# A change to a kernel

A Trainium2 kernel in raw Bass. Each change is traced through the code before it is run; then its result is given, and at the end why.

## The inputs

From the reference program:

~~~python
D_MODEL = 1024
BATCH = 1
SEQ = 256
DEPTH = 2
DEC_BATCH = 8
DEC_SEQ = 1
PAST_LEN = 2048
PAGE_SIZE = 128
N_MIXERS = 2
N_A_LAYERS = (DEPTH + 1) // 2
N_B_LAYERS = DEPTH // 2
CHUNK = 128
GMLP_WIDTH = D_MODEL
GMLP_GROUPS = 8
GMLP_GROUP_DIM = GMLP_WIDTH // GMLP_GROUPS
CONV_WIDTH = 31
CONV_STATE = CONV_WIDTH - 1
N_MEM = 256
XATTN_HEADS = 4
XATTN_HEAD_DIM = D_MODEL // XATTN_HEADS
FFN_DIM = 2816
N_EXPERTS = 8
TOP_K = 2
EXPERT_DIM = 3584
RMS_EPS = 1e-6
LN_EPS = 1e-5
kernel_name = "hybrid_gmlp_conformer_xattn_moe_step"
_drawn_inputs = setup_inputs
def setup_inputs(seed: int = 0) -> dict:
    key = jax.random.key(seed)
    ks = iter(jax.random.split(key, 40))
    def nrm(shape, scale):
        return jax.random.normal(next(ks), shape, jnp.float32) * scale
    def gain(shape):
        return 1.0 + nrm(shape, 0.05)
    d = D_MODEL
    return {
        "x_prompt": nrm((BATCH, SEQ, d), 1.0),
        "x_sample": nrm((DEC_BATCH, DEC_SEQ, d), 1.0),
        "mem_prompt": nrm((BATCH, N_MEM, d), 1.0),
        "cache_mem_k": nrm((DEPTH, DEC_BATCH, N_MEM, XATTN_HEADS, XATTN_HEAD_DIM), 1.0),
        "cache_mem_v": nrm((DEPTH, DEC_BATCH, N_MEM, XATTN_HEADS, XATTN_HEAD_DIM), 1.0),
        "state_conv": nrm((N_B_LAYERS, DEC_BATCH, CONV_STATE, d), 0.5),
        "norm_mix": gain((DEPTH, d)),
        "norm_xattn": gain((DEPTH, d)),
        "norm_ffn": gain((DEPTH, d)),
        "norm_mem": gain((DEPTH, d)),
        "norm_final": gain((d,)),
        "w_xq": nrm((DEPTH, d, d), d ** -0.5),
        "w_xk": nrm((DEPTH, d, d), d ** -0.5),
        "w_xv": nrm((DEPTH, d, d), d ** -0.5),
        "w_xo": nrm((DEPTH, d, d), d ** -0.5),
        "a_w_in": nrm((N_A_LAYERS, d, 2 * GMLP_WIDTH), d ** -0.5),
        "a_ln_g": gain((N_A_LAYERS, GMLP_WIDTH)),
        "a_ln_b": nrm((N_A_LAYERS, GMLP_WIDTH), 0.02),
        "a_w_s": nrm((N_A_LAYERS, GMLP_GROUPS, CHUNK, CHUNK), CHUNK ** -0.5),
        "a_b_s": 1.0 + nrm((N_A_LAYERS, GMLP_GROUPS, CHUNK), 0.1),
        "a_w_out": nrm((N_A_LAYERS, GMLP_WIDTH, d), GMLP_WIDTH ** -0.5),
        "b_w_pw1": nrm((N_B_LAYERS, d, 2 * d), d ** -0.5),
        "b_w_dw": nrm((N_B_LAYERS, CONV_WIDTH, d), CONV_WIDTH ** -0.5),
        "b_b_dw": nrm((N_B_LAYERS, d), 0.02),
        "b_ln_g": gain((N_B_LAYERS, d)),
        "b_ln_b": nrm((N_B_LAYERS, d), 0.02),
        "b_w_pw2": nrm((N_B_LAYERS, d, d), d ** -0.5),
        "ffn_w_gate": nrm((N_A_LAYERS, d, FFN_DIM), d ** -0.5),
        "ffn_w_up": nrm((N_A_LAYERS, d, FFN_DIM), d ** -0.5),
        "ffn_w_down": nrm((N_A_LAYERS, FFN_DIM, d), FFN_DIM ** -0.5),
        "moe_w_router": nrm((N_B_LAYERS, d, N_EXPERTS), d ** -0.5),
        "moe_w_gate": nrm((N_B_LAYERS, N_EXPERTS, d, EXPERT_DIM), d ** -0.5),
        "moe_w_up": nrm((N_B_LAYERS, N_EXPERTS, d, EXPERT_DIM), d ** -0.5),
        "moe_w_down": nrm((N_B_LAYERS, N_EXPERTS, EXPERT_DIM, d), EXPERT_DIM ** -0.5),
    }
def setup_inputs(seed=0):
    import zlib
    import numpy as np
    out = dict(_drawn_inputs(seed))
    spreads = {}
    factors = {'norm_xattn': 2.901, 'a_ln_b': 2.883}
    for name, (base, spread) in spreads.items():
        noise = np.random.default_rng([zlib.crc32(name.encode()), seed]).standard_normal(out[name].shape)
        drawn = base * np.exp(spread * noise) if base else spread * noise
        out[name] = __import__('jax').numpy.asarray(drawn.astype(out[name].dtype))
    for name, factor in factors.items():
        out[name] = (out[name] * factor).astype(out[name].dtype)
    return out
~~~

## The kernel

This version passes the check below. Parts that the changes do not touch are left out, as marked.

~~~python
from contextlib import ExitStack
import concourse.bass as bass
from concourse import mybir
F32 = mybir.dt.float32
F32R = mybir.dt.float32r
I32 = mybir.dt.int32
ALU = mybir.AluOpType
ACT = mybir.ActivationFunctionType
AX = mybir.AxisListType
P = 128
D = 1024
KT = D // P
TP = 256
TS = 8
T = TP + TS
MEM = 256
HEADS = 4
HD = D // HEADS
CHUNK = 128
TAPS = 31
STATE = TAPS - 1
FFN = 2816
FT = FFN // P
EXPERTS = 8
EDIM = 3584
RMS_EPS = 1e-6
LN_EPS = 1e-5
SCALE = float(HD) ** -0.5
RAW = 6
SPLIT = 3
PIECE = 2048
PC = 256
(V_MEM, V_MIX, V_XATT, V_FFN, V_ALNG, V_ALNB, V_BDW, V_BLNG, V_BLNB, V_DW) = (0, 2, 4, 6, 8, 9, 10, 11, 12, 13)
NV = V_DW + TAPS
PE_CONV = (5, 6, 7)
# ... lines 36 to 42 stand in the diff
        for k in range(4):
            out.append((k, j))
        if j >= 3:
            out.append((4, j - 3))
        if j >= SHARED + 5:
            out.append((5, j - 5))
    for j in range(TAPS - 5, TAPS):
        if j >= TAPS - 3:
            out.append((4, j))
        out.append((5, j))
    return out
CONV = conv_units()
EARLY = 4
PE_UNITS = [(k, j) for k in PE_CONV for j in range(PE_TAPS[k])]
def pe_share(o):
    return PE_UNITS[len(PE_UNITS) * o // 8:len(PE_UNITS) * (o + 1) // 8]
EC = 512
CH = EDIM // EC
CAP = 128
# ... lines 62 to 93 left out
        groups.append(g)
    return out, groups, first
PIECES, GROUP, FIRST = dense_pieces()
ND = len(PIECES)
assert ND % RAW == 0 and ND % SPLIT == 0
EP = []
for _c in range(CH):
    EP += [("g", _c, 0), ("g", _c, 1), ("u", _c, 0), ("u", _c, 1)]
    if _c:
        EP += [("d", _c - 1, 0), ("d", _c - 1, 1)]
EP += [("d", CH - 1, 0), ("d", CH - 1, 1)]
NE = len(EP)
assert NE % RAW == 0 and NE % SPLIT == 0
OPEN = 4
TURN = [(0, p) for p in range(OPEN, NE - 2)] + [(1, p) for p in range(OPEN)] + [(0, NE - 2), (0, NE - 1)]
LAST_TURN = [(0, p) for p in range(OPEN, NE)]
PAIRS = 2 * T
ROWS = (P, P, TS)
# ... lines 112 to 118 stand in the diff
    + [("rms_ffn0", 1), ("rms_mix1", 1), ("state_t", 4), ("pconv", len(PE_CONV)), ("ln_a1", 1), ("k_tok1", 4), ("ln_b1", 1), ("c_tok", 4)]
    + [(n + "1", c) for n, c in _ATT] + [("ya", 3), ("route", 1), ("yb", 3), ("pos", 2)]
):
    AUX[_name] = _n
    _n += _count
def job_no(name, j=0):
    kind = name[:-1]
# ... lines 126 to 132 stand in the diff
READ = {n: (KT - 1) * i for i, n in enumerate(["a_out", "o0", "pw2"])}
XN = {n: 8 * i for i, n in enumerate(["mix0", "mixed", "conv"])}
SQ = {n: i + 1 for i, n in enumerate(["mix0", "in_v", "xatt0", "ffn0", "mix1", "xatt1"])}
class Own:
    def __init__(self, eng, chain):
        self.eng, self.chain, self.count, self.waited = eng, chain, 0, 0
    def __call__(self, ins):
        self.count += 1
        return ins.then_inc(self.chain, 1)
    def settle(self, lag=0):
        self.until(self.count - lag)
    def until(self, count):
        if count > self.waited:
            self.waited = count
            self.eng.wait_ge(self.chain, count)
def build_step(nc, ctx, a, out):
    place = [-(-nc.sbuf_base // 32) * 32]
    def at(name, shape, dt, off=None):
# ... lines 151 to 153 left out
        if off is None:
            off = place[0]
            place[0] += -(-size // 32) * 32
        assert off % 32 == 0 and off + size <= nc.sbuf_usable_end, (name, off + size, nc.sbuf_usable_end)
        return nc.alloc_sbuf_tensor_at(name, shape, dt, offset=off)
    def sem(name):
        return ctx.enter_context(nc.semaphore(name))
    raw = at("raw", [P, RAW, PIECE], F32)
    whi = at("whi", [P, SPLIT, PIECE], F32R)
    wlo = at("wlo", [P, SPLIT, PIECE], F32R)
# ... lines 164 to 166 left out
    stat_off = place[0]
    stat = at("stat", [P, 3, T], F32)
    sprob = at("sprob", [P, 2, TS * HEADS], F32)
    pick = at("pick", [P, TS, TS], F32)
# ... lines 171 to 174 left out
    b_off = place[0]
# ... lines 176 to 178 left out
    sq_off = place[0]
    sq = at("sq", [P, KT, T], F32)
    c_off = place[0]
    memT = at("memT", [P, KT, MEM], F32)
    kT = at("kT", [P, KT, MEM], F32)
    vm = at("vm", [P, 2, D], F32)
    e_off = place[0]
# ... lines 186 to 200 left out
    pT = at("pT", [P, 2, HEADS, TP], F32, e_off + 8448)
    qs = at("qs", [TS, D], F32, e_off + 16640)
    kv = at("kv", [P, 3, 2, D], F32, e_off + 20736)
    va = at("va", [P, 2, D], F32, e_off)
    vb = at("vb", [P, 2, D], F32, c_off + 8192)
    vc = at("vc", [P, 2, D], F32, sq_off)
    dq = at("dq", [P, 4, 4, P], F32, e_off + 8448)
    sc = at("sc", [P, 2, TS * HEADS], F32, e_off + 45312)
    att = at("att", [P, 64], F32, e_off + 45568)
    psm = at("psm", [TS * HEADS, MEM], F32, e_off + 45824)
    pr = at("pr", [P, 2, HEADS, MEM], F32, sq_off)
# ... lines 212 to 255 left out
    landed = [sem(f"raw{i}_landed") for i in range(RAW)]
    hi_done, lo_done, piece_done, tile0_done = sem("hi_done"), sem("lo_done"), sem("piece_done"), sem("tile0_done")
    evac = [sem(f"bank{i}_evac") for i in range(4)]
    aux_ready = sem("aux_ready")
    aux_free = [sem(f"aux{i}_free") for i in range(4)]
    act_own, dve_own, pool_own = sem("act_own"), sem("dve_own"), sem("pool_own")
    x_done, xn_done, xh_done, xoh_done, osh_done, mh_done, m_done, sq_done = (
        sem(n) for n in ("x_done", "xn_done", "xh_done", "xoh_done", "osh_done", "mh_done", "m_done", "sq_done"))
    consts, ld_x, ld_rows, ld_ws, ld_misc, ld_state, ld_wr, ld_grow = (
        sem(n) for n in ("consts", "ld_x", "ld_rows", "ld_ws", "ld_misc", "ld_state", "ld_wr", "ld_grow"))
    ld_gain = sem("ld_gain")
    ld_mem = [sem(f"ld_mem{m}") for m in range(2)]
    kv_in = [sem(f"kv{i}_in") for i in range(3)]
    mem_sum, mem_root, mem_n, ws_masked, kst_out, vm_out, stored, eps_set = (
        sem(n) for n in ("mem_sum", "mem_root", "mem_n", "ws_masked", "kst_out", "vm_out", "stored", "eps_set"))
    ah_done, a_done, lnsq_done, lnv_done, conv_done, nmax_done, p_done, snmax_done, sp_done, vused, pad_done = (
        sem(n) for n in ("ah_done", "a_done", "lnsq_done", "lnv_done", "conv_done", "nmax_done", "p_done", "snmax_done",
                         "sp_done", "vused", "pad_done"))
    gate_gap, gate_exp, mask_done, flag_ready, moe_const = (
        sem(n) for n in ("gate_gap", "gate_exp", "mask_done", "flag_ready", "moe_const"))
    t_ready, xt_ready, idx_ready, sca_ready, prep_ready = (
        sem(n) for n in ("t_ready", "xt_ready", "idx_ready", "sca_ready", "prep_ready"))
    tok_stored, xn_ready, xg_in, idx_done, ot_done, scattered, ot_free, zeroed, yl_in, part_added = (
        sem(n) for n in ("tok_stored", "xn_ready", "xg_in", "idx_done", "ot_done", "scattered", "ot_free", "zeroed", "yl_in",
                         "part_added"))
    silu_done, hTh_done, xeh_done, oeh_done = (sem(n) for n in ("silu_done", "hTh_done", "xeh_done", "oeh_done"))
# ... lines 282 to 289 stand in the diff
    y_stored, taps_done = sem("y_stored"), sem("taps_done")
    x_read = sem("x_read")
    fin_start, fin_sum, fin_root, fin_done = (sem(n) for n in ("fin_start", "fin_sum", "fin_root", "fin_done"))
    def by_row_tiles(w):
        return w.rearrange("(t p) n -> p t n", p=P)
    W = {"a_in": by_row_tiles(a["a_w_in"][0]), "a_out": by_row_tiles(a["a_w_out"][0]),
         "gate": by_row_tiles(a["ffn_w_gate"][0]), "up": by_row_tiles(a["ffn_w_up"][0]),
         "down": by_row_tiles(a["ffn_w_down"][0]), "pw1": by_row_tiles(a["b_w_pw1"][0]),
         "pw2": by_row_tiles(a["b_w_pw2"][0])}
    for i in range(2):
        for n in "qkvo":
            W[f"x{n}{i}"] = by_row_tiles(a[f"w_x{n}"][i])
    moe = {"g": a["moe_w_gate"].rearrange("o e (t p) n -> p (o e t) n", p=P),
           "u": a["moe_w_up"].rearrange("o e (t p) n -> p (o e t) n", p=P),
           "d": a["moe_w_down"].rearrange("o e (t p) n -> p (o e t) n", p=P)}
    def moe_source(e, p):
        kind, c, half = EP[p]
        if kind == "d":
            return moe["d"][:, bass.ds(e * (EDIM // P) + 4 * c, 4), half * EC:(half + 1) * EC]
        return moe[kind][:, bass.ds(e * KT + 4 * half, 4), c * EC:(c + 1) * EC]
    def place_no(ps, e, i):
        return ND + ps * (EXPERTS * NE) + e * NE + OPEN + i
    def chunk(ps, e, c):
        return 2 + 7 * EXPERTS * ps + 7 * e + c
    def parts_rows(x):
        return x[0:2 * TP, :].rearrange("(t p k) d -> p t k d", p=P, k=2)
    def tile_ready(n, o):
        return (tile0_done, GROUP[n] + 1) if o == 0 else (piece_done, n + 1)
    def tile_out(n, o):
        return evac[2 * (GROUP[n] % 2) + o], GROUP[n] // 2 + 1
    def stage_out(stage, count):
        return tile_out(FIRST[stage] + count - 1, 1)
    def ring_slot(r):
        return kv[:, r % 3, :, :], (kv_in[r % 3], 16 * (r // 3 + 1))
    def key_slot(i, r):
        return ring_slot(12 * i + r)
# ... lines 326 to 333 stand in the diff
        return tile_out(FIRST[stage] + (k // 2 + 1) * (count // 4) - 1, k % 2)
    def job_out(name, j=0):
        n = job_no(name, j)
        return aux_free[n % 4], n // 4 + 1
    def job_bank(name, j=0):
        return bank[4 + job_no(name, j) % 4]
    def piece_bank(n, o):
        return bank[2 * (GROUP[n] % 2) + o]
    block = ctx.enter_context(nc.Block())
    @block.sync
    def _(sp):
        for m in range(2):
            sp.dma_start(mem_in[:, m, :], a["mem_prompt"][0, m * P:(m + 1) * P, :]).then_inc(ld_mem[m], 16)
        for n, (w, k0, nk, c0, _, _) in enumerate(PIECES):
            if n == 2:
                sp.dma_start(x_in[:, 0:2, :], a["x_prompt"][0].rearrange("(m p) d -> p m d", p=P)).then_inc(ld_x, 16)
                sp.dma_start(x_in[0:TS, 2, :], a["x_sample"].rearrange("b s d -> (b s) d")).then_inc(ld_x, 16)
                sp.dma_start(ws_in[:, :, :], a["a_w_s"][0].rearrange("g t s -> t g s")).then_inc(ld_ws, 16)
            if n >= RAW:
# ... lines 353 to 360 left out
        def run_pass(ps):
            for p in range(OPEN):
                load(ps, 0, p - OPEN, 0, p)
            if isinstance(ps, int) and ps == 0:
                for e in range(EXPERTS - 1):
                    for i, (de, p) in enumerate(TURN):
                        load(ps, e, i, de, p)
            else:
                with sp.Fori(0, EXPERTS - 1) as e:
                    for i, (de, p) in enumerate(TURN):
                        load(ps, e, i, de, p)
        def end_pass(ps):
            for i, (de, p) in enumerate(LAST_TURN):
# ... lines 374 to 393 left out
    def _(pool):
# ... lines 395 to 408 left out
        def store_memory(i, stage):
            pool.wait_ge(*stage_out(f"v{i}", 4))
            pool.dma_start(out["v"][i, 0].rearrange("(m p) h d -> p m (h d)", p=P), vm[:, :, :]).then_inc(vm_out, 16)
            pool.wait_ge(*job_out(f"k_tok{i}", 3))
            pool.dma_start(out["k"][i, 0].rearrange("(m p) h d -> p m (h d)", p=P), stage[:, :, :]).then_inc(kst_out, 16)
        def load_caches(i):
            for r in range(8):
                h, half = r // 2, r % 2
                if r >= 3:
                    pool.wait_ge(*keys_free(i, r - 3))
                dst, (loaded, _) = key_slot(i, r)
                pool.dma_start(dst.rearrange("p m d -> p (m d)").rearrange("p (s m d) -> p s m d", s=4, m=2),
                               a["cache_mem_k"][i, 4 * half:4 * half + 4, :, h, :].rearrange("s (m p) d -> p s m d", p=P))\
                    .then_inc(loaded, 16)
            for s in VALUES:
                if s < 3:
                    pool.wait_ge(*keys_free(i, s + 5))
                elif s < 5:
                    pool.wait_ge(dq_done, 16 * (i + 1))
# ... lines 428 to 438 stand in the diff
        pool.wait_ge(*job_out("v_smp", 1))
        pool.dma_start(out["chunk"].rearrange("l b s d -> (l b s) d"), vs_out[:, :]).then_inc(stored, 16)
        pool.wait_ge(kst_out, 16)
        pool.wait_ge(stored, 16)
        pool.wait_ge(x_done, XW["mixed"] + 8)
        load_caches(0)
        pool.wait_ge(x_done, XW["att0"] + 8)
        own(pool.memset(zeros[:, :, :], 0.0))
        own.settle()
        for t in range(2):
            pool.dma_start(parts_rows(parts_dram)[:, t, :, :], zeros[:, :, :]).then_inc(zeroed, 16)
        pool.dma_start(parts_dram[2 * TP:PAIRS, :].rearrange("(p k) d -> p k d", k=2), zeros[0:TS, :, :]).then_inc(zeroed, 16)
        pool.wait_ge(zeroed, 48)
        pool.wait_ge(piece_done, FIRST["pw1"])
        pool.memset(ce[:, :, 0:STATE], 0.0).then_inc(pad_done, 1)
        for half in range(2):
            src = a["state_conv"][0, 4 * half:4 * half + 4].rearrange("s j d -> (s j) d")
            pool.dma_start(st_in[:, half, :], src).then_inc(ld_state, 16)
# ... lines 457 to 468 left out
        pool.wait_ge(vm_out, 32)
# ... lines 470 to 534 left out
    def _(pe):
        def aux(name, j=0):
            n = job_no(name, j)
            if n >= 4:
                pe.wait_ge(aux_free[n % 4], n // 4)
            return bank[4 + n % 4]
        def product(stage, count, hi, lo, ready=None, tokens_stationary=False, start=0, post=None):
            last_read = FIRST[stage] + 3 if stage in READ else None
            for n in range(FIRST[stage] + start, FIRST[stage] + start + count):
                _, k0, nk, _, opens, closes = PIECES[n]
                g = GROUP[n]
                pe.wait_ge(lo_done, n + 1)
                for o in range(2):
# ... lines 548 to 550 left out
                    for k in range(nk):
                        if ready is not None and n == FIRST[stage] and o == 0:
                            pe.wait_ge(ready[0], ready[1] + k + 1)
                        w_hi = whi[:, n % SPLIT, k * PC:(k + 1) * PC]
                        w_lo = wlo[:, n % SPLIT, k * PC:(k + 1) * PC]
# ... lines 556 to 576 left out
        def channel_sum(job, src, waits, order=range(KT)):
            y = aux(job)
# ... lines 579 to 585 left out
        def turn(dst, src, rows_):
            return pe.transpose(dst, src, ident[0:rows_, 0:rows_])
        pe.wait_ge(consts, 2)
        pe.wait_ge(ld_gain, 16)
        turn(aux("gain")[:, 0:2 * KT], rows[0:2 * KT, 0, :], 2 * KT).then_inc(aux_ready, 1)
        pe.wait_ge(mem_n, 2)
        for j in range(4):
            y = aux("mem_t", j)
# ... lines 594 to 602 left out
        y = aux("vec")
        for t in range(3):
            n_rows = min(P, NV * KT - t * P)
            mm = turn(y[:, t * P:t * P + n_rows], rows[0:n_rows, t, :], n_rows)
        mm.then_inc(aux_ready, 1)
        pe.wait_ge(ld_x, 32)
        for k in range(KT):
            y = aux("x_t", k)
            for m in range(2):
                turn(y[:, m * P:(m + 1) * P], x_in[:, m, k * P:(k + 1) * P], P)
            turn(y[:, TP:T], x_in[0:TS, 2, k * P:(k + 1) * P], TS).then_inc(aux_ready, 1)
        pe.wait_ge(ld_ws, 16)
        for j in range(2):
            y = aux("ws_t", j)
            for gg in range(4):
                mm = turn(y[:, gg * P:(gg + 1) * P], ws_in[:, 4 * j + gg, :], P)
            mm.then_inc(aux_ready, 1)
        pe.matmul(aux("ws_0")[:, 0:KT], ones[0:1, :], ws_in[0:1, :, 0], start=True, stop=True).then_inc(aux_ready, 1)
        conv_bank = {}
        def conv_share(n):
            for k, j in pe_share(n - FIRST["k1"]):
                u = PE_UNITS.index((k, j))
                if j == 0:
                    pe.wait_ge(glu_done, KT)
                    conv_bank[k] = aux("pconv", PE_CONV.index(k))
# ... lines 628 to 631 left out
        def keys_turned(i):
            pe.wait_ge(*stage_out(f"k{i}", 4))
            for j in range(4):
                y = aux(f"k_tok{i}", j)
                m, half = j // 2, j % 2
                for kk in range(4):
                    mm = turn(y[:, kk * P:(kk + 1) * P], kT[:, 4 * half + kk, m * P:(m + 1) * P], P)
# ... lines 639 to 650 left out
        def samples_turned():
            for j in range(2):
                y = aux("v_smp", j)
                for kk in range(4):
                    mm = turn(y[0:TS, kk * P:(kk + 1) * P], vT[:, 4 * j + kk, TP:T], P)
                mm.then_inc(aux_ready, 1)
        for j in range(4):
            y = aux("v_tok", j)
            c, half = j % 2, j // 2
            pe.wait_ge(lnv_done, 4 * half + 4)
            for kk in range(4):
                mm = turn(y[:, kk * P:(kk + 1) * P], vT[:, 4 * half + kk, c * CHUNK:(c + 1) * CHUNK], P)
# ... lines 663 to 666 left out
        for j in range(4):
            y = aux("mixed", j)
# ... lines 669 to 681 left out
        def attention(i):
            def spread(h):
                for jj in range(4):
                    j = 4 * h + jj
                    y = aux(f"q_bc{i}", j)
                    pe.wait_ge(dq_done, 16 * i + j + 1)
                    pe.matmul(y[:, :], ones[:, :], dq[:, jj, :, :].rearrange("p b n -> p (b n)"),
                              start=True, stop=True).then_inc(aux_ready, 1)
            def scores(j):
                y = aux(f"scores{i}", j)
# ... lines 692 to 700 left out
            for h in range(HEADS - 1):
                product(f"q{i}", 1, x_hi, x_lo, start=h + 1)
                spread(h)
            pe.wait_ge(*tile_out(FIRST[f"q{i}"] + 1, 1))
            scores(0)
            scores(1)
            pe.wait_ge(*stage_out(f"q{i}", 4))
            scores(2)
            scores(3)
            spread(HEADS - 1)
            for j in range(4):
                tt, mt = j // 2, j % 2
                y = aux(f"p_t{i}", j)
                pe.wait_ge(p_done, 4 * i + tt + 3)
                for h in range(HEADS):
                    mm = turn(y[:, h * P:(h + 1) * P], pr[:, tt, h, mt * P:(mt + 1) * P], P)
                mm.then_inc(aux_ready, 1)
            pe.wait_ge(*job_out(f"q_bc{i}", 15))
            y = aux(f"s_t{i}")
            for mt in range(2):
# ... lines 721 to 727 stand in the diff
                    for mt in range(2):
# ... lines 729 to 751 stand in the diff
            for k in range(KT):
                mm = turn(y[:, k * TS:(k + 1) * TS], qs[:, k * P:(k + 1) * P], TS)
            mm.then_inc(aux_ready, 1)
            if i == 0:
                product("o0", 4, x_hi, x_lo, (x_done, XW["att0"]))
        attention(0)
        normed_product("gate_up", 22, "ffn0")
        for start in range(3):
            pe.wait_ge(a_done, min(FT, KT * (start + 1)))
            product("down", 1, ah[:, :, :], al[:, :, :], start=start)
        product("down", 9, ah[:, :, :], al[:, :, :], start=3)
        normed_product("pw1", 8, "mix1")
        pe.wait_ge(ld_state, 32)
        for j in range(4):
            y = aux("state_t", j)
            half, kq = j // 2, j % 2
            for kk in range(4):
                mm = turn(y[:, kk * 120:(kk + 1) * 120], st_in[:, half, (4 * kq + kk) * P:(4 * kq + kk + 1) * P], 4 * STATE)
# ... lines 770 to 776 left out
        for j in range(4):
            y = aux("c_tok", j)
            for kk in range(4):
                k = 4 * (j % 2) + kk
                if j < 2:
                    mm = turn(y[0:STATE, kk * P:(kk + 1) * P], ce[:, k, TP:TP + STATE], P)
                else:
                    mm = turn(y[0:TS, kk * P:(kk + 1) * P], se[:, k, :, STATE], P)
# ... lines 785 to 788 left out
        def residual_turned(name, half):
            for tt, n_rows in TT:
                y = aux(name, tt)
                for kk in range(4):
                    k = 4 * half + kk
                    pe.wait_ge(*residual_out("o1", 4, k))
                    mm = turn(y[0:n_rows, kk * P:(kk + 1) * P], hT[:, k, tt * P:tt * P + n_rows], P)
# ... lines 796 to 807 left out
        route = aux("route")
# ... lines 809 to 815 left out
        y = aux("pos", 0)
# ... lines 817 to 823 left out
        y = aux("pos", 1)
# ... lines 825 to 837 left out
        def tokens_turned(ps, e, half, dst=XB):
# ... lines 839 to 841 left out
            for k in range(4):
                mm = turn(dst[:, k * P:(k + 1) * P], xg[:, (4 * half + k) * P:(4 * half + k + 1) * P], P)
# ... lines 844 to 855 left out
        def transposes(ps, e, c, side):
            pe.wait_ge(h_done, chunk(ps, e, c) + 1)
            pe.wait_ge(hTl_done, chunk(ps, e, c))
            for k in range(4):
                mm = turn(TB[:, k * P:(k + 1) * P], hb[:, side, k * P:(k + 1) * P], P)
            mm.then_inc(t_ready, 1)
        def piece(ps, e, i, de, p, slot, last=False):
# ... lines 863 to 878 left out
            if half == 0:
# ... lines 880 to 883 left out
                elif kind == "u":
# ... lines 885 to 889 left out
            elif opens and kind == "g":
                pe.wait_ge(xel_done, 2 * (8 * ps + x) + 2)
            y = {"g": G[side], "u": U[side], "d": ACC[half]}[kind]
            n = (OPEN + i) % SPLIT
# ... lines 894 to 906 left out
        def expert(ps, e, slot):
            for i, (de, p) in enumerate(TURN):
                piece(ps, e, i, de, p, slot)
        def last_expert(ps):
            e = EXPERTS - 1
            for i, (de, p) in enumerate(LAST_TURN):
                piece(ps, e, i, de, p, e % 2, last=True)
            for j, dst in enumerate((XB, TB, ACC[0], ACC[1], G[1], U[1])):
# ... lines 915 to 950 left out
    def _(act):
# ... lines 952 to 954 left out
        def split(n):
            act.wait_ge(landed[n % RAW], 16 * (n // RAW + 1))
            if n >= SPLIT:
                act.wait_ge(piece_done, n - SPLIT + 1)
            w = width(n)
            act.activation(whi[:, n % SPLIT, 0:w], raw[:, n % RAW, 0:w], ACT.Copy).then_inc(hi_done, 1)
        def pieces(stage, count, post=None, start=0, tail=None):
            for n in range(FIRST[stage] + start, FIRST[stage] + start + count):
                if post is not None:
                    post(n)
                if tail is not None and n == FIRST[stage] + start + count - 1:
                    tail()
                split(n + SPLIT)
        def job_copy(name, j, dst, rows_=P, cols=512):
            act.wait_ge(aux_ready, job_no(name, j) + 1)
            act.activation(dst, job_bank(name, j)[0:rows_, 0:cols], ACT.Copy).then_inc(job_out(name, j)[0], 1)
        def root(job, slot, eps):
            act.wait_ge(aux_ready, AUX[job] + 1)
# ... lines 973 to 978 left out
        def residual_hi(row, before, count, after):
            for k in range(KT):
                if before in READ and k < KT - 1:
                    act.wait_ge(x_read, READ[before] + k + 1)
                elif before in READ:
                    act.wait_ge(piece_done, FIRST[after])
                act.wait_ge(*residual_out(before, count, k))
                act.activation(xh[:, k, :], hT[:, k, :], ACT.Copy, scale=vecs[:, k, row:row + 1]).then_inc(xh_done, 1)
        def normed_pieces(stage, count, tag, post=None):
            pieces(stage, 1)
            root("rms_" + tag, 0, eps_r)
            if post is not None:
                post(FIRST[stage])
# ... lines 992 to 1010 left out
        split(0)
        act.wait_ge(*job_out("gain"))
        for k in range(KT):
            act.wait_ge(aux_ready, AUX["mem_t"] + k // 2 + 1)
            act.activation(mh[:, k, :], job_bank("mem_t", k // 2)[:, (k % 2) * MEM:(k % 2 + 1) * MEM], ACT.Copy,
                           scale=vecs[:, k, V_MEM:V_MEM + 1]).then_inc(mh_done, 1)
        split(1)
# ... lines 1018 to 1020 left out
        split(2)
# ... lines 1022 to 1026 left out
        def values(i):
            def post(n):
                for o in range(2):
                    act.wait_ge(*tile_ready(n, o))
                    c = PIECES[n][3]
                    act.activation(vm[:, o, c:c + PC], piece_bank(n, o)[:, 0:PC], ACT.Copy).then_inc(tile_out(n, o)[0], 1)
# ... lines 1033 to 1038 left out
        act.wait_ge(piece_done, FIRST["in_v"])
# ... lines 1040 to 1059 left out
        gelu_u(FIRST["in_u"] + 3)
        feed("mixed")
        split(FIRST["in_u"] + 3 + SPLIT)
        def samples_out(n):
            if n == FIRST["a_out"]:
# ... lines 1065 to 1067 left out
        def attention(i):
            def spread_rows(n):
                h = n - FIRST[f"q{i}"]
                if h == 0:
                    act.wait_ge(qs_done, 2 * (i + 1))
                else:
                    act.wait_ge(*tile_out(n, 1))
                for jj in range(4):
                    j = 4 * h + jj
                    if h > 0:
                        act.wait_ge(aux_ready, job_no(f"q_bc{i}", j - 4) + 1)
# ... lines 1079 to 1082 left out
                    ins.then_inc(dq_done, 1)
            normed_pieces(f"q{i}", 1, f"xatt{i}", spread_rows)
            for h in range(1, HEADS):
                pieces(f"q{i}", 1, start=h)
                spread_rows(FIRST[f"q{i}"] + h)
# ... lines 1088 to 1101 left out
                                         scale=att[:, 24 + 4 * tt + h:25 + 4 * tt + h])
                ins.then_inc(p_done, 1)
            for j in range(3):
                exponent(j)
            divide(0)
            exponent(3)
            for j in range(1, 4):
                divide(j)
            for j in range(4):
                job_copy(f"p_t{i}", j, pT[:, j % 2, :, (j // 2) * P:(j // 2 + 1) * P])
            act.wait_ge(snmax_done, i + 1)
            n32 = TS * HEADS
            act.activation(psm[:, :], job_bank(f"s_t{i}")[0:n32, 0:MEM], ACT.Exp, bias=att[0:n32, 33:34], scale=SCALE,
                           accum_out=att[0:n32, 34:35]).then_inc(job_out(f"s_t{i}")[0], 1)
            def scaled_values(first, last):
                for s in VALUES[first:last]:
                    place, loaded = value_slot(i, s)
                    act.wait_ge(*loaded)
                    for h in range(HEADS):
# ... lines 1121 to 1135 stand in the diff
        pieces("o0", 4, tail=lambda: residual_hi(V_FFN, "o0", 4, "gate_up"))
        def gated(func, split_h):
            def post(n):
                c = (n - FIRST["gate_up" if split_h else "pw1"]) // 2
                gate = (n - FIRST["gate_up"]) % 2 == 0
                for o in range(2):
                    slot = 2 * (c % 2) + o
                    if gate:
                        act.wait_ge(*tile_out(n, o))
                        act.activation(sg[:, slot, :], sg[:, slot, :], func).then_inc(gate_done, 1)
                    elif split_h:
                        act.wait_ge(af_done, 2 * c + o + 1)
                        act.activation(ah[:, 2 * c + o, :], af[:, slot, :], ACT.Copy).then_inc(ah_done, 1)
            return post
        normed_pieces("gate_up", 22, "ffn0", gated(ACT.Silu, True))
        pieces("down", 12, tail=lambda: residual_hi(V_MIX + 1, "down", 12, "pw1"))
        glu_gate = gated(ACT.Sigmoid, False)
        def diag_free(u):
            k, j = PE_UNITS[u]
            q = PE_CONV.index(k)
            return (aux_ready, AUX["pconv"] + q + 1) if j == PE_TAPS[k] - 1 else (diag_used, u - q + 1)
        def diags(n):
            for k, j in pe_share(n - FIRST["k1"]):
# ... lines 1159 to 1163 left out
                if j == PE_TAPS[k] - 1:
                    q = PE_CONV.index(k)
                    act.wait_ge(aux_ready, AUX["pconv"] + q + 1)
                    act.activation(cv[:, k, 0:TP], job_bank("pconv", q)[:, 0:TP], ACT.Identity,
                                   bias=vecs[:, k, V_BDW:V_BDW + 1]).then_inc(job_out("pconv", q)[0], 1)
        def memory_first(n):
            if n == FIRST["k1"] - 1:
                act.wait_ge(piece_done, FIRST["k1"])
# ... lines 1172 to 1174 left out
        for j in range(4):
            half, kq = j // 2, j % 2
            act.wait_ge(aux_ready, AUX["state_t"] + j + 1)
# ... lines 1178 to 1186 left out
        act.wait_ge(vm_out, 16)
# ... lines 1188 to 1210 left out
        def squares(name, half):
            for tt, n_rows in enumerate(ROWS):
# ... lines 1213 to 1217 left out
        for tt, n_rows in enumerate(ROWS):
# ... lines 1219 to 1225 left out
        def split_moe(ps, e, i):
            n = OPEN + i
            act.wait_ge(landed[n % RAW], 16 * (ND // RAW + ps * (EXPERTS * NE // RAW) + e * (NE // RAW) + n // RAW + 1))
            act.wait_ge(piece_done, place_no(ps, e, i) - SPLIT + 1)
            act.activation(whi[:, n % SPLIT, :], raw[:, n % RAW, :], ACT.Copy).then_inc(hi_done, 1)
# ... lines 1231 to 1237 left out
        def piece(ps, e, i, de, p, slot, last=False):
# ... lines 1239 to 1251 left out
            if not last or i + SPLIT < len(LAST_TURN):
                split_moe(ps, e, i + SPLIT)
        def expert(ps, e, slot):
            for i, (de, p) in enumerate(TURN):
# ... lines 1256 to 1260 left out
        def last_expert(ps):
            e = EXPERTS - 1
            for i, (de, p) in enumerate(LAST_TURN):
# ... lines 1264 to 1271 left out
        def run_pass(ps):
            if not (isinstance(ps, int) and ps == 0):
                for n in range(SPLIT):
# ... lines 1275 to 1287 left out
        def finish(added):
            for tt, n_rows in enumerate(ROWS):
# ... lines 1290 to 1309 left out
    def _(dve):
# ... lines 1311 to 1313 left out
        def split(n):
            dve.wait_ge(hi_done, n + 1)
            w = width(n)
            dve.tensor_tensor(wlo[:, n % SPLIT, 0:w], raw[:, n % RAW, 0:w], whi[:, n % SPLIT, 0:w].bitcast(F32),
                              ALU.subtract).then_inc(lo_done, 1)
        def pieces(stage, count, post=None, start=0, tail=None):
            for n in range(FIRST[stage] + start, FIRST[stage] + start + count):
                if post is not None:
                    post(n)
                if tail is not None and n == FIRST[stage] + start + count - 1:
                    tail(n)
                split(n + SPLIT)
        def job_copy(name, j, dst, rows_=P, cols=512):
            dve.wait_ge(aux_ready, job_no(name, j) + 1)
# ... lines 1328 to 1335 left out
        def add_residual(n):
            if not PIECES[n][5]:
                return
            if n == ND - 1:
                for tt, n_rows in enumerate(ROWS):
# ... lines 1341 to 1346 left out
            if f < KT - 1 and n < FIRST["o1"]:
# ... lines 1348 to 1379 left out
        def residual_pieces(stage, count, row, tag):
            pieces(stage, count, lambda n: add_residual(n) if n < FIRST[stage] + count - 1 else None, tail=residual_lo(row, tag))
# ... lines 1382 to 1417 left out
        def layer_norm_a(job, x):
            dve.wait_ge(aux_ready, AUX[job] + 1)
# ... lines 1420 to 1438 left out
        own(dve.memset(pick[:, :, :], 0.0))
        own.settle()
        own(dve.memset(pick[:, :, :].rearrange("p s t -> p (s t)")[:, 0:TS * TS:TS + 1], 1.0))
# ... lines 1442 to 1447 left out
        dve.wait_ge(aux_ready, AUX["gain"] + 1)
# ... lines 1449 to 1456 left out
        split(0)
# ... lines 1458 to 1463 left out
        split(1)
        dve.wait_ge(aux_ready, AUX["vec"] + 1)
# ... lines 1466 to 1472 left out
        split(2)
# ... lines 1474 to 1481 left out
        def add_v(n):
            o = n - FIRST["in_v"]
# ... lines 1484 to 1507 left out
        for j in range(5):
            if j < 4:
                dve.wait_ge(aux_ready, AUX["mixed"] + j + 1)
# ... lines 1511 to 1523 left out
        split(FIRST["in_u"] + 3 + SPLIT)
        residual_pieces("a_out", 4, V_XATT, "xatt0")
        def attention(i):
# ... lines 1527 to 1531 left out
            def sample_scores(h, first=0, last=4):
                for quarter in range(first, last):
                    half, jj = quarter // 2, quarter % 2
                    keys, loaded = key_slot(i, 2 * h + half)
                    keys = keys.rearrange("p m d -> p (m d)").rearrange("p (s m d) -> p s m d", s=4, m=2)
                    dve.wait_ge(*loaded)
                    j = 4 * h + 2 * half + jj
                    dve.wait_ge(aux_ready, job_no(f"q_bc{i}", j) + 1)
                    for s2 in range(2):
                        s = 4 * half + 2 * jj + s2
                        for mt in range(2):
                            k = keys[:, 2 * jj + s2, mt, :]
                            ins = dve.tensor_tensor_reduce(k, k, job_bank(f"q_bc{i}", j)[:, s2 * HD:(s2 + 1) * HD],
                                                           1.0, 0.0, ALU.mult, ALU.add,
                                                           sc[:, mt, s * HEADS + h:s * HEADS + h + 1])
                    ins.then_inc(job_out(f"q_bc{i}", j)[0], 1)
            def largest(j):
                hh, tt = j // 2, j % 2
                c = 4 * tt + 2 * hh
                dve.wait_ge(aux_ready, job_no(f"scores{i}", j) + 1)
# ... lines 1552 to 1555 left out
            n = FIRST[f"q{i}"]
# ... lines 1557 to 1561 left out
            for o in range(2):
                dve.wait_ge(*tile_ready(n, o))
                dve.tensor_tensor(qT[:, o, TP:T], piece_bank(n, o)[:, TP:T], stat[:, 1, TP:T], ALU.mult).then_inc(qs_done, 1)
# ... lines 1565 to 1567 left out
            for h in range(HEADS):
                n = FIRST[f"q{i}"] + h
# ... lines 1570 to 1573 left out
                if h < HEADS - 1:
                    split(n + SPLIT)
# ... lines 1576 to 1585 left out
            sample_scores(HEADS - 1, 0, 1)
            inverse_sum(2)
            inverse_sum(3)
            sample_scores(HEADS - 1, 1)
            n32 = TS * HEADS
            dve.wait_ge(aux_ready, AUX[f"s_t{i}"] + 1)
            own(dve.tensor_reduce(att[0:n32, 32:33], job_bank(f"s_t{i}")[0:n32, 0:MEM], AX.X, ALU.max))
            own.settle()
            dve.tensor_scalar(att[0:n32, 33:34], att[0:n32, 32:33], -SCALE, None, ALU.mult).then_inc(snmax_done, 1)
            dve.wait_ge(*job_out(f"s_t{i}"))
            own(dve.reciprocal(att[0:n32, 35:36], att[0:n32, 34:35]))
            own.settle()
            dve.tensor_scalar(psm[:, :], psm[:, :], att[0:n32, 35:36], None, ALU.mult).then_inc(sp_done, 1)
            dve.wait_ge(aux_ready, AUX[f"ps_t{i}"] + 1)
            for mt in range(2):
                ins = dve.tensor_copy(sprob[:, mt, :], job_bank(f"ps_t{i}")[:, mt * n32:(mt + 1) * n32])
            ins.then_inc(job_out(f"ps_t{i}")[0], 1)
            def weighted_values(first, last):
                for m in range(first, last):
                    s = VALUES[m]
                    place, _ = value_slot(i, s)
                    dve.wait_ge(v_scaled, TS * i + m + 1)
                    for h in range(HEADS):
                        v = place[:, :, h * HD:(h + 1) * HD]
                        ins = dve.scalar_tensor_tensor(out=v[:, 0, :], in0=v[:, 1, :], scalar=sprob[:, 1, s * HEADS + h:s * HEADS + h + 1],
# ... lines 1611 to 1629 stand in the diff
            for o in range(2):
                dve.wait_ge(*tile_ready(n, o))
                dve.tensor_tensor(dst[:, 2 * (c % 2) + o, :], piece_bank(n, o)[:, 0:T], stat[:, 1, :], ALU.mult)\
                    .then_inc(tile_out(n, o)[0], 1)
        def gated(n):
            c = (n - FIRST["gate_up"]) // 2
            if (n - FIRST["gate_up"]) % 2 == 0:
                if c >= 2:
                    dve.wait_ge(af_done, 2 * c - 2)
                scaled_out(n, c, sg)
                return
            if c >= 2:
                dve.wait_ge(a_done, 2 * c - 2)
            scaled_out(n, c, af)
            for o in range(2):
                slot = 2 * (c % 2) + o
                dve.wait_ge(gate_done, 2 * c + o + 1)
                dve.wait_ge(*tile_out(n, o))
                dve.tensor_tensor(af[:, slot, :], sg[:, slot, :], af[:, slot, :], ALU.mult).then_inc(af_done, 1)
# ... lines 1649 to 1655 left out
        def glu(n):
            c = (n - FIRST["pw1"]) // 2
            if (n - FIRST["pw1"]) % 2 == 0:
# ... lines 1659 to 1683 left out
        def glu_post(n):
            if n == FIRST["k1"] - 1:
                memory_lo(1, xh, xl, x_done)
            glu(n)
            o = n - FIRST["pw1"]
# ... lines 1689 to 1702 left out
        def with_conv(n):
            o, left = n - FIRST["k1"], len(CONV) - 5 * EARLY
# ... lines 1705 to 1725 left out
        dve.wait_ge(aux_ready, AUX["route"] + 1)
# ... lines 1727 to 1755 left out
        split(ND - 1 + SPLIT)
# ... lines 1757 to 1764 left out
        dve.wait_ge(aux_ready, AUX["pos"] + 1)
# ... lines 1766 to 1775 left out
        def split_moe(ps, e, i):
            n = OPEN + i
            dve.wait_ge(hi_done, place_no(ps, e, i) + 1)
            dve.tensor_tensor(wlo[:, n % SPLIT, :], raw[:, n % RAW, :], whi[:, n % SPLIT, :].bitcast(F32),
                              ALU.subtract).then_inc(lo_done, 1)
        def build_sf(column):
            for tt, n_rows in enumerate(ROWS):
# ... lines 1783 to 1811 left out
        def gates():
            dve.wait_ge(aux_ready, AUX["pos"] + 2)
# ... lines 1814 to 1837 left out
        def piece(ps, e, i, de, p, slot, last=False):
# ... lines 1839 to 1850 left out
            if kind == "g" and half == 0 and de == 0 and not opens:
# ... lines 1852 to 1856 left out
                elif c == 1:
                    build_sf(e + 1)
                elif c == 3:
                    slots_out(ps, e + 1, 1 - slot)
                elif c == 4:
                    tokens_normed(ps, e + 1, 1 - slot)
                elif c in (5, 6):
                    tokens_lo(ps, e + 1, c - 5, 1 - slot)
            if not last or i + SPLIT < len(LAST_TURN):
                split_moe(ps, e, i + SPLIT)
        def expert(ps, e, slot):
            for i, (de, p) in enumerate(TURN):
                piece(ps, e, i, de, p, slot)
        def last_expert(ps):
            e = EXPERTS - 1
            for i, (de, p) in enumerate(LAST_TURN):
# ... lines 1873 to 1879 left out
            for j, src in enumerate((XB, TB, ACC[0], ACC[1], G[1], U[1])):
# ... lines 1881 to 1884 left out
        def run_pass(ps):
            if not (isinstance(ps, int) and ps == 0):
# ... lines 1887 to 1890 left out
                for n in range(SPLIT):
# ... lines 1892 to 1914 left out
        def finish(added):
            dve.wait_ge(y_added, added + 6)
            dve.wait_ge(ld_grow, 16)
            for tt, n_rows in enumerate(ROWS):
# ... lines 1919 to 1941 left out
_OUT = [("y", (1, TP, D)), ("ys", (TS, 1, D)), ("k", (2, 1, MEM, HEADS, HD)), ("v", (2, 1, MEM, HEADS, HD)),
        ("conv_p", (1, 1, STATE, D)), ("conv_s", (1, TS, STATE, D)), ("chunk", (1, TS, 1, D))]
def kernel(**inputs):
# ... lines 1945 to 1957 left out
    return tuple(r.results[0]["out_" + name] for name, _ in _OUT)
~~~

## The check

Each version is built for the chip and then run in the instruction-level simulator with its race detector on. The run must end, and the outputs must be finite and agree with the reference within bounds. A version can fail by a data race, a semaphore race, a deadlock, NaN or inf, wrong values, a read of memory that it has not written, or a refusal by the build. The simulator fills memory that was never written with NaN and refuses most reads of bytes that still belong to an earlier tile.

## Change 1, to the kernel above

~~~diff
--- before.py
+++ after.py
@@ -36,7 +36,7 @@
 SHARED = 11
 PE_TAPS = {5: SHARED, 6: TAPS, 7: TAPS}
 DIAGS = 8
-VALUES = (0, 3, 4, 1, 2, 5, 6, 7)
+VALUES = (0, 3, 4, 1, 2, 5, 7, 6)
 def conv_units():
     out = []
     for j in range(TAPS):
@@ -112,7 +112,7 @@
 SCATTER = ((0, 0), (1, 0), (2, 0), (0, 1), (1, 1), (2, 1))
 AUX, _n = {}, 0
 _ATT = [("rms_xatt", 1), ("q_bc", 12), ("scores", 4), ("q_bd", 4), ("p_t", 4), ("s_t", 1), ("o_a", 1), ("ps_t", 1),
-        ("o_b", 3), ("s_o", 2), ("os_t", 1)]
+        ("o_b", 2), ("s_o", 2), ("o_c", 1), ("os_t", 1)]
 for _name, _count in (
     [("gain", 1), ("mem_t", 4), ("vec", 1), ("x_t", 8), ("ws_t", 2), ("ws_0", 1), ("rms_mix0", 1), ("k_tok0", 4), ("ln_a0", 1), ("ln_b0", 1),
      ("v_tok", 4), ("mixed", 4), ("v_smp", 2)] + [(n + "0", c) for n, c in _ATT]
@@ -126,7 +126,7 @@
     if kind == "q_bc" and j >= 12:
         return AUX["q_bd" + name[-1]] + j - 12
     if kind == "o_t":
-        return AUX["o_b" + name[-1]] + j - 1 if j else AUX["o_a" + name[-1]]
+        return AUX[("o_a", "o_b", "o_b", "o_c")[j] + name[-1]] + (j == 2)
     return AUX[name] + j
 XW = {n: 8 * i for i, n in enumerate(["mix0", "mixed", "xatt0", "att0", "ffn0", "mix1", "mem1", "conv", "xatt1", "att1"])}
 FEED = {n: 8 * i for i, n in enumerate(["mix0", "mixed", "xatt0", "ffn0", "mix1", "conv", "xatt1"])}
@@ -282,8 +282,8 @@
     h_done, hTl_done, xel_done, oel_done, y_added, sf_built, prep_done, pos_moved = (
         sem(n) for n in ("h_done", "hTl_done", "xel_done", "oel_done", "y_added", "sf_built", "prep_done", "pos_moved"))
     ld_frow, wr_scaled, tok_sum, tok_root = (sem(n) for n in ("ld_frow", "wr_scaled", "tok_sum", "tok_root"))
-    v_scaled, v_summed, va_in, vb_in, vc_in, vd_in, dq_done, qs_done = (
-        sem(n) for n in ("v_scaled", "v_summed", "va_in", "vb_in", "vc_in", "vd_in", "dq_done", "qs_done"))
+    v_scaled, v_summed, va_in, vb_in, vc_in, dq_done, qs_done = (
+        sem(n) for n in ("v_scaled", "v_summed", "va_in", "vb_in", "vc_in", "dq_done", "qs_done"))
     samples_done, lnx_done, rsum_done, lnm_done = sem("samples_done"), sem("lnx_done"), sem("rsum_done"), sem("lnm_done")
     gate_done, af_done, glu_done, diag_done, diag_used = (
         sem(n) for n in ("gate_done", "af_done", "glu_done", "diag_done", "diag_used"))
@@ -326,8 +326,10 @@
     def keys_free(i, r):
         return job_out(f"q_bc{i}", 4 * (r // 2) + 2 * (r % 2) + 1)
     def value_slot(i, s):
-        if 3 <= s <= 6:
-            place, loaded = ((va, va_in), (vb, vb_in), (vc, vc_in), (vm, vd_in))[s - 3]
+        if s in (3, 6):
+            return va[:, :, :], (va_in, 16 * (2 * i + s // 3))
+        if s in (4, 5):
+            place, loaded = ((vb, vb_in), (vc, vc_in))[s - 4]
             return place[:, :, :], (loaded, 16 * (i + 1))
         return ring_slot(12 * i + 8 + (0, 1, 2, 7).index(s))
     def residual_out(stage, count, k):
@@ -428,11 +430,8 @@
                     pool.wait_ge(aux_ready, job_no(f"scores{i}", 3) + 1)
                 elif s == 5:
                     pool.wait_ge(aux_ready, job_no(f"p_t{i}", 3) + 1)
-                elif s == 6:
-                    pool.wait_ge(vm_out, 16 * (i + 1))
-                    pool.wait_ge(aux_ready, job_no(f"o_t{i}", 3) + 1)
                 else:
-                    pool.wait_ge(vused, (TS - 1) * i + 1)
+                    pool.wait_ge(vused, (TS - 1) * i + (1 if s == 7 else 2))
                 dst, (loaded, _) = value_slot(i, s)
                 pool.dma_start(dst, a["cache_mem_v"][i, s].rearrange("(m p) h d -> p m (h d)", p=P)).then_inc(loaded, 16)
         store_memory(0, kst)
@@ -721,7 +720,7 @@
                 mm = turn(y[0:TS * HEADS, mt * P:(mt + 1) * P], sc[:, mt, :], P)
             mm.then_inc(aux_ready, 1)
             pe.wait_ge(*job_out(f"p_t{i}", 3))
-            for j in range(4):
+            def outputs(j):
                 y = aux(f"o_t{i}", j)
                 for ff in range(2):
                     f = 2 * j + ff
@@ -729,23 +728,27 @@
                         mm = pe.matmul(y[:, ff * TP:(ff + 1) * TP], vm[:, mt, f * P:(f + 1) * P], pT[:, mt, f // 2, :],
                                        start=(ff == 0 and mt == 0), stop=(mt == 1), skip_group_check=True)
                 mm.then_inc(aux_ready, 1)
-                if j == 0:
-                    y = aux(f"ps_t{i}")
-                    pe.wait_ge(sp_done, i + 1)
-                    for mt in range(2):
-                        mm = turn(y[:, mt * 32:(mt + 1) * 32], psm[:, mt * P:(mt + 1) * P], TS * HEADS)
-                    mm.then_inc(aux_ready, 1)
-            y = [aux(f"s_o{i}", 0), aux(f"s_o{i}", 1)]
-            for m, s in enumerate(VALUES):
-                v, _ = value_slot(i, s)
-                pe.wait_ge(v_summed, TS * i + m + 1)
-                for c in range(2):
-                    mm = pe.matmul(y[c][0:TS, :], pick[:, s, :], v[:, 0, c * 512:(c + 1) * 512],
-                                   start=(m == 0), stop=(m == TS - 1))
-                    if m == TS - 1:
-                        mm.then_inc(aux_ready, 1)
-                if m < TS - 1:
-                    mm.then_inc(vused, 1)
+            def sample_sums(y):
+                for m, s in enumerate(VALUES):
+                    v, _ = value_slot(i, s)
+                    pe.wait_ge(v_summed, TS * i + m + 1)
+                    for c in range(2):
+                        mm = pe.matmul(y[c][0:TS, :], pick[:, s, :], v[:, 0, c * 512:(c + 1) * 512],
+                                       start=(m == 0), stop=(m == TS - 1))
+                        if m == TS - 1:
+                            mm.then_inc(aux_ready, 1)
+                    if m < TS - 1:
+                        mm.then_inc(vused, 1)
+            outputs(0)
+            y = aux(f"ps_t{i}")
+            pe.wait_ge(sp_done, i + 1)
+            for mt in range(2):
+                mm = turn(y[:, mt * 32:(mt + 1) * 32], psm[:, mt * P:(mt + 1) * P], TS * HEADS)
+            mm.then_inc(aux_ready, 1)
+            outputs(1)
+            outputs(2)
+            sample_sums([aux(f"s_o{i}", 0), aux(f"s_o{i}", 1)])
+            outputs(3)
             y = aux(f"os_t{i}")
             pe.wait_ge(*job_out(f"s_o{i}", 0))
             pe.wait_ge(*job_out(f"s_o{i}", 1))
@@ -1121,15 +1124,18 @@
                         v = place[:, 0, h * HD:(h + 1) * HD]
                         ins = act.activation(v, v, ACT.Copy, scale=sprob[:, 0, s * HEADS + h:s * HEADS + h + 1])
                     ins.then_inc(v_scaled, 1)
-            for j in range(4):
+            def outputs_hi(j):
                 act.wait_ge(aux_ready, job_no(f"o_t{i}", j) + 1)
                 act.activation(xh[:, 2 * j:2 * j + 2, 0:TP],
                                job_bank(f"o_t{i}", j)[:, :].rearrange("p (f t) -> p f t", f=2), ACT.Copy).then_inc(xoh_done, 1)
+            for j in range(3):
+                outputs_hi(j)
                 if j == 0:
                     act.wait_ge(*job_out(f"ps_t{i}"))
                 scaled_values(j, j + 1)
-            scaled_values(4, TS)
+            scaled_values(3, TS)
             job_copy(f"s_o{i}", 1, qs[:, 512:D], TS)
+            outputs_hi(3)
             act.wait_ge(*job_out(f"os_t{i}"))
             act.activation(xh[:, :, TP:T], os8[:, :, :], ACT.Copy).then_inc(osh_done, 1)
         attention(0)
@@ -1611,19 +1617,22 @@
                                                        in1=v[:, 0, :], op0=ALU.mult, op1=ALU.add)
                     ins.then_inc(v_summed, 1)
             dve.wait_ge(*job_out(f"ps_t{i}"))
-            for j in range(4):
+            def outputs_lo(j):
                 dve.wait_ge(xoh_done, 4 * i + j + 1)
                 dve.tensor_tensor(xl[:, 2 * j:2 * j + 2, 0:TP], job_bank(f"o_t{i}", j)[:, :].rearrange("p (f t) -> p f t", f=2),
                                   xh[:, 2 * j:2 * j + 2, 0:TP].bitcast(F32), ALU.subtract).then_inc(job_out(f"o_t{i}", j)[0], 1)
+            for j in range(3):
+                outputs_lo(j)
                 weighted_values(j, j + 1)
-            split(FIRST[f"q{i}"] + HEADS - 1 + SPLIT)
-            weighted_values(4, TS)
+            weighted_values(3, TS)
             job_copy(f"s_o{i}", 0, qs[:, 0:512], TS)
             job_copy(f"os_t{i}", 0, os8[:, :, :].rearrange("p k s -> p (k s)"), P, KT * TS)
+            outputs_lo(3)
             dve.wait_ge(osh_done, i + 1)
             dve.wait_ge(*job_out(f"o_t{i}", 3))
             for k in range(KT):
                 dve.tensor_tensor(xl[:, k, TP:T], os8[:, k, :], xh[:, k, TP:T].bitcast(F32), ALU.subtract).then_inc(x_done, 1)
+            split(FIRST[f"q{i}"] + HEADS - 1 + SPLIT)
         attention(0)
         residual_pieces("o0", 4, V_FFN, "ffn0")
         def scaled_out(n, c, dst):
~~~

### Trace

1. The hunks in order.
 - `VALUES` ends in 7, 6 instead of 6, 7.
 - `_ATT`: `("o_b", 3), ("s_o", 2)` becomes `("o_b", 2), ("s_o", 2), ("o_c", 1)`, which alters PSUM job numbers and banks.
 - `job_no` maps "o_t" j=0..3 to o_a, o_b, o_b+1, o_c.
 - Semaphore `vd_in` is dropped.
 - `value_slot`: value 6 moves from `vm` to `va`, and `va_in` counts two loads per layer.
 - Pool: value 6 no longer waits on `vm_out` and o_t 3. It waits on `vused`.
 - PE: the sample sums run before the fourth output product.
 - ACT: `outputs_hi(3)` comes after the `s_o` copy.
 - DVE: `outputs_lo(3)` comes after the `os_t` copy, and `split(...)` goes to the end of attention.

2. Job numbers. For layer 0, gain is 0, rms_xatt0 34, q_bc 35-46, scores 47-50, q_bd 51-54, p_t 55-58, s_t 59, o_a 60, ps_t 61, o_b 62-63, s_o 64-65, o_c 66, os_t 67. The old and new lists both hold eight jobs from o_a to os_t, so later numbers stay. Layer 1 is 53 higher: o_a 113, o_c 119, os_t 120. `+ (j == 2)` gives o_t 2 = 63, and o_t 3 = 66 + False = 66.

3. Does PE issue in that order? It runs `outputs(0)`, ps_t, `outputs(1)`, `outputs(2)`, then `sample_sums([aux(s_o 0), aux(s_o 1)])`, `outputs(3)`, os_t: 60, 61, 62, 63, 64, 65, 66, 67. `aux_ready` rises once per job, and the two s_o increments occur at m=7, c=0 then c=1. Every `job_no + 1` threshold therefore names the right matmul; MATMULs complete in program order.

4. Banks (number mod 4): 60→0, 61→1, 62→2, 63→3, 64→0, 65→1, 66→2, 67→3. `aux` waits `aux_free[n % 4]` for `n // 4`.
 - 64 needs o_a freed by `outputs_lo(0)`; 65 needs ps_t freed by DVE's copy.
 - 66 needs 62 freed by `outputs_lo(1)`; 67 needs 63 freed by `outputs_lo(2)`.
 - All of those frees precede `weighted_values(3, TS)` on DVE.

 Each bank's increments still come in job order, so no threshold is met by a different job's release.

5. Could PE, ACT and DVE form a cycle? PE in `sample_sums` at m=0 waits `v_summed` 1.
 - DVE gets there after `outputs_lo(0)`, which needs `xoh_done` 1 from ACT, which needs job 60.
 - At m=1 and m=2 DVE needs lo(1) and lo(2), hence hi(1), hi(2) and jobs 62, 63. PE has issued both before the sums.
 - For m=3..7 neither engine asks for o_t 3, since both run `(3, TS)` first.
 - ACT then copies `s_o` 1 and DVE copies `s_o` 0. PE runs 66 without needing these copies, then os_t, which waits on both.
 - ACT's hi(3) waits for 66. DVE copies os_t and then lo(3) waits hi(3). ACT's wait for os_t's copy comes after hi(3).

 DVE's os_t copy precedes its need of hi(3), and hi(3) does not wait for that copy. The chain ends without a cycle.

6. Pool loads against the sums, layer 0. Order: 0, 3, 4, 1, 2, 5, 7, 6. Value 5 waits p_t 3, which precedes the outputs. Value 7 waits `vused` 1, raised by PE at m=0. Value 6 waits `vused` 2, raised at m=1. ACT reaches value 7 at m=6 and value 6 at m=7, after PE can have done m=0 and m=1 from loads already issued. Layer 1 has 7 increments before it: thresholds 8 and 9, its m=0 and m=1. `(TS - 1) * i` is 7, agreeing with `if m < TS - 1`.

7. Does value 6 overwrite value 3 in `va` too early? Value 3 stands at m=1. ACT scales it, DVE waits `v_scaled`, writes `v[:, 0]` and raises `v_summed`, PE waits `v_summed` 2 and raises `vused` to 2 on its c=1 matmul. The DMA waits for that, and ACT and DVE touched the buffer before it through the chain. Closed by `(1 if s == 7 else 2)`.

8. Value 7's slot: `ring_slot(12 * i + 11)` is slot 2, and value 0 is index 8, also slot 2. `vused` 1 is value 0's last read. Ring loads keep the order 8, 9, 10, 11, so the `kv_in` thresholds hold.

9. `va_in`: value 3 gives 16*(2i+1), value 6 gives 16*(2i+2), that is 16, 32, 48, 64. With a wait for only the first one's 16, as ACT has for value 3, two DMAs in flight on one semaphore would be unsafe, as the Trainium skill's DMA page warns. Here value 6's DMA starts only after `vused` 2, downstream of ACT's wait for value 3. Layer 1's value 3 waits scores1, which PE issues after layer 0's m=7. No overlap.

10. The removed waits. `vm_out` and o_t 3 protected value 6's write into `vm`; that write is gone. The next printed writer of `vm` is `values(1)` on ACT. `act.wait_ge(vm_out, 16)` stands among the later ACT lines, though the call itself is left out; PE has issued layer 0's outputs before it can produce v1. Pool also has `pool.wait_ge(vm_out, 32)`. Whether a left-out buffer aliases `vm` earlier cannot be seen.

11. `va` now lives until m=7. `va` spans `e_off` to `e_off + 8192`; `pT` begins at +8448, `qs` at +16640, `kv` at +20736. Printed writers of `pT`, `qs` and `kv` in attention miss it. Pool's `zeros` memset waits `x_done` of att0, which follows os_t and so PE's m=7. Left-out buffers at `e_off` are unseen.

12. `xh`/`xl` and the o0 product. PE waits `x_done`. DVE raises it after `osh_done` and `job_out(o_t, 3)`, the latter being lo(3) itself. ACT's hi(3) precedes the `osh_done` activation. Rows 6-7 are therefore complete. `os8` is written by DVE's copy, and the later read follows `osh_done`, which ACT raises only after `job_out(os_t)`; a real semaphore round trip covers the same-engine read.

13. The moved split handles piece q+6, which is o0's third piece. ACT's hi half comes from `pieces(..., start=3)`, earlier in ACT's program. PE wants lo_done q+7 only in o0. o0 starts from `x_done`, which DVE raises before the split. The next DVE split, q+7, follows, so `lo_done` stays in order. No wait between the old and new place asks for it. Layer 1's o1 behaves likewise.

14. Values: ACT, DVE and PE all index `VALUES[m]`, and PE picks row `pick[:, s, :]`, so the swap only alters summation order.

15. Forecast: every traced place closes. The riskiest new access is the DMA of value 6 into `va`, closed by `vused` at 7i+2. What remains is aliasing in unseen lines, so a pass is expected.

Verdict before the run: it passes the check (chance of passing: 90 in 100).

### Result

The version passed the check. It also gave the right result on a Trainium2 chip.

## Why change 1 passed

A near version deadlocked:

~~~text
DeadlockException: Deadlock detected!
simulate(): machine quiescent with 65 timeline(s) still parked — deadlock:
  core 0 I-1563: parked on SemWait { wait: SyncWait { sync_type: semaphore, id: 122, ant_name: Some("x_done"), wait_mode: sem_ge_imm, wait_value: Some(32), wait_reg: None }, receive_overhead_ns: 35 }
  core 0 I-15920: parked on SemWait { wait: SyncWait { sync_type: semaphore, id: 114, ant_name: Some("aux_ready"), wait_mode: sem_ge_imm, wait_value: Some(66), wait_reg: None }, receive_overhead_ns: 8 }
[cut]
~~~

From that version to this one:

~~~diff
--- before.py
+++ after.py
@@ -113,5 +113,5 @@
 AUX, _n = {}, 0
 _ATT = [("rms_xatt", 1), ("q_bc", 12), ("scores", 4), ("q_bd", 4), ("p_t", 4), ("s_t", 1), ("o_a", 1), ("ps_t", 1),
-        ("o_b", 1), ("s_o", 2), ("o_c", 2), ("os_t", 1)]
+        ("o_b", 2), ("s_o", 2), ("o_c", 1), ("os_t", 1)]
 for _name, _count in (
     [("gain", 1), ("mem_t", 4), ("vec", 1), ("x_t", 8), ("ws_t", 2), ("ws_0", 1), ("rms_mix0", 1), ("k_tok0", 4), ("ln_a0", 1), ("ln_b0", 1),
@@ -127,5 +127,5 @@
         return AUX["q_bd" + name[-1]] + j - 12
     if kind == "o_t":
-        return AUX[("o_a", "o_b", "o_c", "o_c")[j] + name[-1]] + (j == 3)
+        return AUX[("o_a", "o_b", "o_b", "o_c")[j] + name[-1]] + (j == 2)
     return AUX[name] + j
 XW = {n: 8 * i for i, n in enumerate(["mix0", "mixed", "xatt0", "att0", "ffn0", "mix1", "mem1", "conv", "xatt1", "att1"])}
@@ -747,7 +747,6 @@
             mm.then_inc(aux_ready, 1)
             outputs(1)
-            sums = [aux(f"s_o{i}", 0), aux(f"s_o{i}", 1)]
             outputs(2)
-            sample_sums(sums)
+            sample_sums([aux(f"s_o{i}", 0), aux(f"s_o{i}", 1)])
             outputs(3)
             y = aux(f"os_t{i}")
~~~

The weakest point is the wait numbering. `aux_ready` counts completed jobs, and each wait on it is for `job_no(...) + 1`, so the increments must come in job-number order. That rule is in the code.

Here PE runs o_a 60, ps_t 61, o_b 62 and 63, s_o 64 and 65, o_c 66, os_t 67. `sample_sums([aux(f"s_o{i}", 0), aux(f"s_o{i}", 1)])` stands after `outputs(2)`, whose job is 63, so ACT's `outputs_hi(2)` needs `aux_ready` 64 and gets it before any sum.

In the near version s_o took 63 and 64, and the third output product took o_c, 65. PE still issued `outputs(2)` before `sample_sums(sums)`, so `aux_ready` stood at 64 after it, while `outputs_hi(2)` waited for 65 + 1 = 66. The missing two increments come only at the sums' m = 7. The sums need `v_summed`, which needs DVE past `outputs_lo(2)`, which needs `xoh_done` from `outputs_hi(2)`.

The message prints `aux_ready` 66, which fits that wait. Its `x_done` 32 is likely Pool's `pool.wait_ge(x_done, XW["att0"] + 8)`, 24 + 8, a consequence. It does not name the engines.

The trace in hindsight. Steps 2, 3 and 5 decided it: the job numbers 60 to 67, PE's issue order, and the chain from the sums through DVE and ACT, all recounted and right. The near version breaks exactly the match step 3 checked.

Step 11 left buffers at `e_off` in unseen lines open, and step 10 left an earlier alias of `vm` open. The pass shows that no race or wrong value came of either in the simulator, and the chip run gave the right result.

To carry over. When jobs that share one counting semaphore are renumbered or reissued, check that the order in which their increments fire equals the job-number order, above all for a job whose increment waits on consumers of a later one.
